# A change to a kernel

A Trainium2 kernel in raw Bass. Each change is traced through the code before it is run; then its result is given, and at the end why.

## The inputs

From the reference program:

~~~python
D_MODEL = 2048
BATCH = 1
SEQ = 256
DEPTH = 1
MEM_LEN = 256
MEM_HEADS = 4
MEM_HEAD_DIM = D_MODEL // MEM_HEADS
BLOCK_Q = 128
SB_HEADS = 8
SB_HEAD_DIM = D_MODEL // 16
SB_WIDTH = SB_HEADS * SB_HEAD_DIM
DIFF_HEADS = 8
DIFF_V_DIM = D_MODEL // 16
DIFF_QK_DIM = DIFF_V_DIM // 2
DIFF_Q_WIDTH = DIFF_HEADS * 2 * DIFF_QK_DIM
DIFF_WIDTH = DIFF_HEADS * DIFF_V_DIM
MIX_WIDTH = SB_WIDTH + DIFF_WIDTH
IN_SPLITS = (SB_WIDTH, SB_WIDTH, SB_WIDTH, DIFF_Q_WIDTH, DIFF_Q_WIDTH, DIFF_WIDTH)
IN_WIDTH = sum(IN_SPLITS)
ROPE_DIM = DIFF_QK_DIM // 4
ROPE_THETA = 500000.0
PEER_HEADS = 8
N_KEYS = 128
N_EXPERTS = N_KEYS * N_KEYS
PEER_TOPK = 16
PEER_QUERY_DIM = 256
PEER_HALF = PEER_QUERY_DIM // 2
PEER_TOKEN_BLOCK = 128
LN_EPS = 1e-5
RMS_EPS = 1e-6
DEEPNORM_ALPHA = (2 * DEPTH) ** 0.25
DEEPNORM_BETA = (8 * DEPTH) ** -0.25
kernel_name = "hybrid_stickbreak_diffattn_peer_deepnorm"
_drawn_inputs = setup_inputs
def setup_inputs(seed: int = 0) -> dict:
    key = jax.random.key(seed)
    ks = jax.random.split(key, 24)
    f32 = jnp.float32
    beta = DEEPNORM_BETA
    nrm = lambda k, shape: jax.random.normal(k, shape, dtype=f32)
    col_scale = jnp.concatenate([jnp.ones((2 * SB_WIDTH,), f32), beta * jnp.ones((SB_WIDTH,), f32),
                                 jnp.ones((2 * DIFF_Q_WIDTH,), f32), beta * jnp.ones((DIFF_WIDTH,), f32)])
    mkv_scale = jnp.concatenate([jnp.ones((D_MODEL,), f32), beta * jnp.ones((D_MODEL,), f32)])
    return {
        "x": nrm(ks[0], (BATCH, SEQ, D_MODEL)),
        "mem": nrm(ks[1], (BATCH, MEM_LEN, D_MODEL)),
        "w_in": nrm(ks[2], (DEPTH, D_MODEL, IN_WIDTH)) * (D_MODEL ** -0.5) * col_scale,
        "sb_norm_gain": 1.0 + 0.02 * nrm(ks[3], (DEPTH, SB_HEADS, SB_HEAD_DIM)),
        "df_lambda": 0.1 * nrm(ks[4], (DEPTH, 4, DIFF_QK_DIM)),
        "df_subln_gain": 1.0 + 0.02 * nrm(ks[5], (DEPTH, DIFF_V_DIM)),
        "w_o": nrm(ks[6], (DEPTH, MIX_WIDTH, D_MODEL)) * (MIX_WIDTH ** -0.5) * beta,
        "ln1_gain": 1.0 + 0.02 * nrm(ks[7], (DEPTH, D_MODEL)),
        "ln1_bias": 0.02 * nrm(ks[8], (DEPTH, D_MODEL)),
        "w_mq": nrm(ks[9], (DEPTH, D_MODEL, D_MODEL)) * (D_MODEL ** -0.5),
        "w_mkv": nrm(ks[10], (DEPTH, D_MODEL, 2 * D_MODEL)) * (D_MODEL ** -0.5) * mkv_scale,
        "w_mo": nrm(ks[11], (DEPTH, D_MODEL, D_MODEL)) * (D_MODEL ** -0.5) * beta,
        "ln2_gain": 1.0 + 0.02 * nrm(ks[12], (DEPTH, D_MODEL)),
        "ln2_bias": 0.02 * nrm(ks[13], (DEPTH, D_MODEL)),
        "w_pq": nrm(ks[14], (DEPTH, D_MODEL, PEER_HEADS * PEER_QUERY_DIM)) * (D_MODEL ** -0.5),
        "peer_sub_keys": nrm(ks[15], (DEPTH, 2, N_KEYS, PEER_HALF)) * (PEER_HALF ** -0.5),
        "peer_u": nrm(ks[16], (DEPTH, N_EXPERTS, D_MODEL)) * (D_MODEL ** -0.5),
        "peer_v": nrm(ks[17], (DEPTH, N_EXPERTS, D_MODEL)) * beta,
        "ln3_gain": 1.0 + 0.02 * nrm(ks[18], (DEPTH, D_MODEL)),
        "ln3_bias": 0.02 * nrm(ks[19], (DEPTH, D_MODEL)),
    }
def setup_inputs(seed=0):
    import zlib
    import numpy as np
    out = dict(_drawn_inputs(seed))
    spreads = {}
    factors = {'df_lambda': 3.234,
     'ln3_gain': 23.036,
     'ln3_bias': 23.541,
     'df_subln_gain': 2.676,
     'sb_norm_gain': 2.927}
    for name, (base, spread) in spreads.items():
        noise = np.random.default_rng([zlib.crc32(name.encode()), seed]).standard_normal(out[name].shape)
        drawn = base * np.exp(spread * noise) if base else spread * noise
        out[name] = __import__('jax').numpy.asarray(drawn.astype(out[name].dtype))
    for name, factor in factors.items():
        out[name] = (out[name] * factor).astype(out[name].dtype)
    return out
~~~

## The kernel

This version passes the check below. Parts that the changes do not touch are left out, as marked.

~~~python
import math
from collections import namedtuple
from contextlib import ExitStack
import concourse.bass as bass
from concourse import mybir
F32 = mybir.dt.float32
F32R = mybir.dt.float32r
U32 = mybir.dt.uint32
ALU = mybir.AluOpType
ACT = mybir.ActivationFunctionType
AX_X = mybir.AxisListType.X
P = 128
BANK = 512
# ... lines 14 to 18 left out
ALPHA = 2.0 ** 0.25
class Steps:
    def __init__(self, eng, sem):
        self.eng, self.sem, self.base, self.n = eng, sem, 0, 0
    def did(self, ins):
        ins.then_inc(self.sem, 1)
        self.n += 1
    def wait(self, but=0):
        self.eng.wait_ge(self.sem, self.base + self.n - but)
    def enter(self, i, per):
        self.start, self.per = self.base + self.n, per
        self.base, self.n = self.start + i * per, 0
    def leave(self, times):
        assert self.n == self.per, (self.n, self.per)
        self.base, self.n = self.start + times * self.per, 0
def layer_program(nc, x, mem, w_in, sb_gain, df_lambda, df_gain, w_o, ln1_g, ln1_b, w_mq, w_mkv,
                  w_mo, ln2_g, ln2_b, w_pq, sub_keys, peer_u, peer_v, ln3_g, ln3_b, rope, out):
    D = x.shape[2]
    NT = x.shape[1] // P
    T = NT * P
    KB = D // P
    SK = 2
    NS = KB // SK
    NP = D // BANK
# ... lines 43 to 51 left out
    SB_SCALE, DF_SCALE, M_SCALE = DH ** -0.5, QD ** -0.5, (D // MH) ** -0.5
# ... lines 53 to 57 left out
    x2_dram = nc.dram_tensor("x2_scratch", (P, NT * D), F32, kind="Internal").ap()
# ... lines 59 to 61 left out
    with ExitStack() as ctx:
        def sb(name, cols, dt=F32):
            return ctx.enter_context(nc.sbuf_tensor(name, [P, cols], dt))
        def sem(name):
            return ctx.enter_context(nc.semaphore(name))
        RC = NT * D
        RAW, SPLIT = 8, 4
        SC = SK * BANK
        base = -(-nc.sbuf_base // 32) * 32
        TEMPS = 5632
        MASKS = 3 * P + T
        arena = sb("arena", 7 * RC + (RAW + 2 * SPLIT) * SC + TEMPS + MASKS + SBW)
        def at(name, col, cols, dt=F32):
            return nc.alloc_sbuf_tensor_at(name, [P, cols], dt, offset=base + 4 * col)
        RING = (RAW + 2 * SPLIT) * SC
        HOME = {n: RING + s * RC for s, n in enumerate((2, 4, 6, 0, 1, 3, 5))}
        TA = RING + 7 * RC
        r0, r1, r2, r3, r4, r5, r6 = [at(f"region{n}", HOME[n], RC) for n in range(7)]
        p0, p1, p3, p4 = [at(f"parts{n}", HOME[n], RC, F32R) for n in (0, 1, 3, 4)]
        ring = at("weight_ring", 0, RING)
        ta = at("temps", TA, TEMPS)
# ... lines 83 to 87 left out
        before, neg_after, neg_ones = [masks[:, n * P:(n + 1) * P] for n in range(3)]
# ... lines 89 to 102 left out
        x1T = coT = x2T = parts(p1, p3)
# ... lines 104 to 106 left out
        z1 = rows(r0)
        x1 = rows(r2)
        df_qk = rows(r3)
        gain_b, bias_b = r4[:, 0:D], r4[:, D:2 * D]
        x_in, mkT, x2 = rows(r5), blocks(r5), rows(r5)
        mem_in, mv, key_scores = rows(r6), rows(r6), rows(r6)
        def slots(r, n, first=0):
# ... lines 114 to 120 left out
        SPREAD = SEARCHES - EARLY - DENSE
        NATIVE = 6 * DENSE
        PER = 18
        PICKED = 16
        GROUPED = P // PICKED
        ET = T - PICKED
# ... lines 127 to 136 left out
        xw = r0
        E = at("experts", 0, NKEY * ET)
# ... lines 139 to 152 left out
        def by_mixed(a):
            return a.rearrange("p (h k q s) -> p h k q s", h=2, q=4, s=32)
        def mixed_parts(q):
            return [(slice((2 * q + n) * T, (2 * q + n + 1) * T), 2 * (q % 2) + n) for n in range(2)]
# ... lines 157 to 161 left out
        small = sb("small", 128)
# ... lines 163 to 172 left out
        k_st = ta[:, 0:512]
        df_st = ta[:, 512:1536].rearrange("p (t q c) -> p t q c", t=NT, q=2)
        ZC = 3 * P
        e_z = [ta[:, 1536 + n * ZC:1536 + (n + 1) * ZC] for n in range(2)]
        sp_z = [ta[:, 2304 + n * ZC:2304 + (n + 1) * ZC] for n in range(2)]
        sb_n = ta[:, 1536:2048].rearrange("p (b c) -> p b c", b=4)
        dfT = [ta[:, 3072 + n * 512:3584 + n * 512] for n in range(2)]
        pT = [ta[:, 3072 + n * 512:3072 + n * 512 + ZC] for n in range(2)]
# ... lines 181 to 187 stand in the diff
        keys_in = ta[:, 0:2 * NKEY]
        Temps = namedtuple("Temps", "sc left cand cand_left hot hot_v val ixf ijf picked top idxf gsum ntop ix pos ij")
        def search_temps(r, c):
            def f(first, cols):
                return r[:, c + first:c + first + cols]
# ... lines 193 to 207 left out
        stats = small[:, 65:113].rearrange("p (t q c) -> p t q c", t=NT, c=6)
        mvar = small[:, 113:117].rearrange("p (t c) -> p t c", t=NT)
        veps, rstd = small[:, 117:119], small[:, 119:121]
        ps = ctx.enter_context(nc.psum_tensor("ps", [P, 8, BANK], F32))
        def bank(b, n=1):
            return ps[:, b:b + n, :].rearrange("p b c -> p (b c)")
        x_landed = [sem(f"x_landed{q}") for q in range(NP)]
        mem_landed, small_landed = sem("mem_landed"), sem("small_landed")
        w_landed = [sem(f"w_landed{s}") for s in range(RAW)]
        hi_ready, lo_ready, w_used = sem("hi_ready"), sem("lo_ready"), sem("w_used")
# ... lines 218 to 224 stand in the diff
        z_ready, dfT_ready, dfT_copied = sem("z_ready"), sem("dfT_ready"), sem("dfT_copied")
        e_ready, sp_ready = sem("e_ready"), sem("sp_ready")
        s_ready, stick_ready = sem("s_ready"), sem("stick_ready")
        smax_ready, p_ready, wexp_in, wexp_out = sem("smax_ready"), sem("p_ready"), sem("wexp_in"), sem("wexp_out")
# ... lines 229 to 233 left out
        var_ready, rstd_ready, x_ready = sem("var_ready"), sem("rstd_ready"), sem("x_ready")
# ... lines 235 to 256 left out
        PS = 2 * NS
# ... lines 258 to 260 left out
        MQ0 = WO0 + NP // 2
        MO0 = MQ0 + NP // 2
        PQ0 = MO0 + NP // 2
        BODIES = SBH // 2
        CREDIT = 2
# ... lines 266 to 269 left out
        def _(sp):
            def load_x(qs):
                for q in qs:
                    cols = slice(q * BANK, (q + 1) * BANK)
                    sp.dma_start(x_in[:, :, cols], x_rows[:, :, cols]).then_inc(x_landed[q], 16)
            def load_pair(w, i, pair, first=False):
                for j in range(PS):
                    if not (first and j < RAW):
                        sp.wait_ge(lo_ready, pair * PS + (j + 1 - RAW))
                    cols = w[0][:, bass.ds(i * 2 * BANK + (j // NS) * BANK, BANK)]
                    src = cols.rearrange("(s k p) n -> s p k n", s=NS, p=P)[j % NS]
                    dst = raw[j % RAW].rearrange("p (k n) -> p k n", k=SK)
                    sp.dma_start(dst, src).then_inc(w_landed[j % RAW], 16)
# ... lines 283 to 286 left out
            sp.dma_start(mem_in, mem_rows).then_inc(mem_landed, 16)
            with sp.Fori(1, IN_PAIRS) as i:
                load_pair(w_in, i, i)
            for w, first_pair in ((w_mkv, MKV0), (w_o, WO0), (w_mq, MQ0), (w_mo, MO0)):
                with sp.Fori(0, w.shape[2] // (2 * BANK)) as i:
                    load_pair(w, i, i + first_pair)
            def load_query_weights(pair, js):
                rows_of = w_pq[0].rearrange("(m q k s) n -> m q s k n", m=2, q=4, k=KB // 2)
                for j in js:
                    sp.wait_ge(lo_ready, (PQ0 + pair) * PS + (j + 1 - RAW))
                    m, k = j % NS // 4, SK * (j % 4)
                    cols = slice((2 * pair + j // NS) * BANK, (2 * pair + j // NS + 1) * BANK)
                    for q in range(4):
# ... lines 300 to 306 stand in the diff
                sp.dma_start(dst, by_mixed(x2[P - PICKED:P, 1, :])[:, c // 4, :, c % 4]).then_inc(spilled, 16)
            load_query_weights(0, range(12, PS))
            load_query_weights(1, range(PS))
            def load_u(i, h, slot):
                src = peer_u[0][bass.ds(i * P, P), h * (D // 2):(h + 1) * (D // 2)]
                src = src.rearrange("(c r) (q x) -> q r c x", c=4, q=4)
                for q in range(4):
                    dst = u_raw[slot][32 * q:32 * q + 32, :].rearrange("p (c x) -> p c x", c=4)
                    sp.dma_start(dst, src[q]).then_inc(u_landed[slot], 16)
            sp.wait_ge(spilled, 16 * 9)
            sp.wait_ge(turned, 32)
            for u in range(US):
                load_u(u // 2, u % 2, u)
            for u in range(US, 8):
                sp.wait_ge(u_turned, u - US + 1)
                load_u(u // 2, u % 2, u % US)
            with sp.Fori(0, (UNITS - 8) // 6 - 0) as n:
                for k in range(6):
                    u = 8 + k
                    sp.wait_ge(u_turned, n * 6 + (u - US + 1))
                    load_u(n * 3 + u // 2, u % 2, u % US)
            for u in range(8 + (UNITS - 8) // 6 * 6, UNITS):
                sp.wait_ge(u_turned, u - US + 1)
                load_u(u // 2, u % 2, u % US)
            def load_gates(i, b):
                sp.dma_start(g_ring[b][:, 0:ET], gates_by_expert[bass.ds(i * P, P), 0:ET]).then_inc(g_landed[b], 16)
            def load_v(i, b, first=False):
                for n in range(2):
                    if first and b == 0:
                        sp.wait_ge(u_turned, UNITS - n)
                    elif not first:
                        sp.wait_ge(v_lo_ready, i * 4 + (2 * n + 2 - 8))
                    sp.dma_start(v_raw[2 * b + n], peer_v[0][bass.ds(i * NKEY, NKEY), n * HALF:(n + 1) * HALF])\
                        .then_inc(v_landed[2 * b + n], 16)
            sp.wait_ge(g_added, NT * PH * TOPK * 16)
# ... lines 342 to 345 left out
            with sp.Fori(1, NKEY // 2) as i:
                for b in range(2):
                    sp.wait_ge(e_scaled, i * 2 + (b - 1))
                    load_gates(i * 2 + b, b)
                    load_v(i * 2 + b, b)
            for n in range(2 * NT):
                t, cols = n // 2, slice(n % 2 * D // 2, (n % 2 + 1) * D // 2)
                sp.wait_ge(y_ready, n + 1)
                sp.dma_start(out_rows[:, t, cols], y_out[:, t, cols]).then_inc(y_stored, 16)
            sp.wait_ge(y_stored, 16 * 2 * NT)
        @block.tensor
        def _(pe):
            def turn(src, group, nth):
                if nth >= 4:
                    pe.wait_ge(turned_taken, nth - 3)
                for k in (2 * group, 2 * group + 1):
                    for t in range(NT):
                        c = (k % 2) * T + t * P
                        m = nc.tensor.transpose(ps[:, 4 + nth % 4, c:c + P], src[:, t, k * P:(k + 1) * P], ident[:, :])
                m.then_inc(turned, 1)
            def slices(kind, js, pair, acts, par, spare):
                b0 = 2 * par
                for j in js:
                    if j % NS == 0:
                        pe.wait_ge(proj_taken, pair * 2 + j // NS + CREDIT - spare)
                    pe.wait_ge(lo_ready, pair * PS + j + 1)
                    hi, lo = w_hi[j % SPLIT], w_lo[j % SPLIT]
                    for k in range(SK):
                        kk = j % NS * SK + k
                        a_hi, a_lo = acts[0][kk], acts[1][kk]
                        first, last = kk == 0, kk == KB - 1
                        if kind == "rows":
                            for t in range(NT):
                                for n, (a, w) in enumerate(((a_hi, hi), (a_hi, lo), (a_lo, hi))):
                                    m = nc.tensor.matmul(ps[:, b0 + t, :], a[:, t * P:(t + 1) * P],
                                                         w[:, k * BANK:(k + 1) * BANK],
                                                         start=first and n == 0, stop=last and n == 2)
                        else:
                            for nb in range(4):
                                for n, (a, w) in enumerate(((a_hi, hi), (a_lo, hi), (a_hi, lo))):
                                    m = nc.tensor.matmul(ps[:, b0 + nb // 2, (nb % 2) * T:(nb % 2 + 1) * T],
                                                         w[:, k * BANK + nb * P:k * BANK + (nb + 1) * P], a,
                                                         start=first and nb % 2 == 0 and n == 0,
                                                         stop=last and nb % 2 == 1 and n == 2,
                                                         skip_group_check=True)
                    m.then_inc(w_used, 1)
            def panel(kind, s, pair, acts):
                slices(kind, range(s * NS, (s + 1) * NS), pair, acts, s, 1)
            def section(kind, first_pair, pairs, acts):
                with pe.Fori(first_pair, first_pair + pairs) as pair:
                    for s in range(2):
                        panel(kind, s, pair, acts)
            def rest_of_pair(pair, acts):
                slices("cols", range(4, NS), pair, acts, 0, 1)
                panel("cols", 1, pair, acts)
# ... lines 401 to 417 left out
            def attention_body(b, kind):
# ... lines 419 to 470 left out
                for hh in range(2):
                    pe.wait_ge(pT_copied, b * 2 + hh + 1 + CREDIT)
# ... lines 473 to 480 left out
                pe.wait_ge(o_normed, b * 2 + 1 + CREDIT)
# ... lines 482 to 484 left out
                slices(kind, range(12, 16), pair, memT, 0, 0)
                pe.wait_ge(o_normed, b * 2 + 2 + CREDIT)
# ... lines 487 to 489 left out
            with pe.Fori(0, BODIES // 2) as b:
                attention_body(b, "cols")
            with pe.Fori(BODIES // 2, BODIES) as b:
                attention_body(b, "rows")
# ... lines 494 to 511 stand in the diff
                for t in range(NT):
                    for kb in range(MB):
                        m = nc.tensor.matmul(ps[:, 4 + h, t * T:(t + 1) * T], cqT[:, h * MB + kb, t * P:(t + 1) * P],
                                             mkT[:, h * MB + kb, :], start=kb == 0, stop=kb == MB - 1)
# ... lines 516 to 533 left out
                m.then_inc(co_ready, 1)
            pe.wait_ge(co_copied, KB // 2)
            section("rows", MO0, NP // 2, coT)
            pe.wait_ge(keys_landed, 16)
            for n in range(2):
# ... lines 539 to 545 stand in the diff
                for t in range(NT):
                    for n in range(4):
                        m = nc.tensor.matmul(ps[:, 4 + 2 * s + t, n * P:(n + 1) * P], pq_st[s][:, n, t * P:(t + 1) * P],
# ... lines 549 to 555 stand in the diff
                key_products(pair, 1)
            def native_unit(i, h, slot, b):
                pe.wait_ge(u_turned, i * 2 + (h + 1))
                for k in range(KB // 2):
                    kk = h * (KB // 2) + k
                    m = nc.tensor.matmul(ps[:, b, 0:ET], u_t[slot][:, k * P:(k + 1) * P], xw[:, kk * T:kk * T + ET],
                                         start=kk == 0, stop=kk == KB - 1)
# ... lines 563 to 586 left out
            done = NATIVE // 2 + SPREAD * PER // 2
# ... lines 588 to 632 left out
        def _(act):
# ... lines 634 to 639 left out
            act.sem_inc(proj_taken, CREDIT)
            act.sem_inc(ks_copied, CREDIT)
            act.sem_inc(oT_copied, CREDIT)
            act.sem_inc(gelu_ready, HELD)
            act.sem_inc(pT_copied, CREDIT)
            def copy_turned(dst, nth, groups):
                for g in groups:
# ... lines 647 to 661 stand in the diff
                    if isinstance(pair, int) and nth > QUERY_LOADS:
                        act.wait_ge(w_landed[j % RAW], QUERY_LOADS * 16 + (nth - QUERY_LOADS) * 64)
                    else:
                        act.wait_ge(w_landed[j % RAW], nth * 16)
                    if not start:
                        act.wait_ge(w_used, pair * PS + (j + 1 - SPLIT))
                    nc.scalar.activation(w_hi[j % SPLIT], raw[j % RAW], ACT.Copy).then_inc(hi_ready, 1)
            def take(kind, dst, col, pair, s, b0):
                act.wait_ge(w_used, pair * PS + (s + 1) * NS)
                if kind == "rows":
                    nc.scalar.activation(dst[:, :, bass.ds(col, BANK)], ps[:, b0:b0 + 2, :],
# ... lines 673 to 681 stand in the diff
                with act.Fori(0, pairs) as i:
                    split_pair(i + first_pair,
                               lambda s: take(kind, dst, (i * 2 + s) * width, i + first_pair, s, 2 * s))
            for n in range(2):
                copy_turned(p0, 0, range(4 * n, 4 * n + 4))
                split_hi(0, range(2 * n, 2 * n + 2), start=True)
            act.wait_ge(roped, 1)
            nc.scalar.activation(lam_e, lam_s, ACT.Exp).then_inc(roped, 1)
            section("cols", r1, 0, 2, 2 * BANK)
# ... lines 691 to 694 left out
            def attention_body(b, kind):
                for hh in range(2):
                    act.wait_ge(dfT_ready, b * 2 + hh + 1)
                    nc.scalar.activation(dfT[hh], ps[:, 4 + hh, :], ACT.Copy).then_inc(dfT_copied, 1)
                pair = b + MKV0
                for hh in range(2):
                    act.wait_ge(z_ready, b * 2 + hh + 1)
                    for dst, src, func, scale in ((e_z[hh], ps[:, 2 + hh, 0:ZC], ACT.Copy, SB_SCALE),
                                                  (sp_z[hh], e_z[hh], ACT.Abs, 1.0), (sp_z[hh], sp_z[hh], ACT.Exp, -1.0)):
                        steps.did(nc.scalar.activation(dst, src, func, scale=scale))
                        steps.wait()
                    nc.scalar.activation(sp_z[hh], sp_z[hh], ACT.Ln, bias=1.0).then_inc(e_ready, 1)
                    split_hi(pair, (4 + 2 * hh, 5 + 2 * hh))
                act.wait_ge(smax_ready, b + 1)
                for hh in range(2):
                    for st in range(2):
# ... lines 711 to 713 left out
                        m = nc.scalar.activation(s_t1[hh][:, st, :], s_t1[hh][:, st, :], ACT.Exp,
                                                 bias=nmx[:, 4 + n:5 + n], scale=DF_SCALE,
# ... lines 716 to 720 left out
                dst, width = (r5, 2 * BANK) if kind == "cols" else (mv, BANK)
# ... lines 722 to 730 left out
                for hh in range(2):
                    act.wait_ge(pT_ready, b * 2 + hh + 1)
                    nc.scalar.activation(pT[hh], ps[:, 4 + hh, 0:ZC], ACT.Copy).then_inc(pT_copied, 1)
# ... lines 734 to 740 left out
                nc.scalar.activation(p1[:, bass.ds(b * 2 * T, 2 * T)], ps[:, 2, :], ACT.Copy).then_inc(oT_hi, 1)
                split_hi(pair, range(16, 19))
                take(kind, dst, i * 2 * width + width, pair, 1, 0)
                split_hi(pair, [19])
                act.wait_ge(oT_ready, b * 2 + 2)
                nc.scalar.activation(p1[:, bass.ds(b * 2 * T + SBH * T, 2 * T)], ps[:, 7, :],
                                     ACT.Copy).then_inc(oT_hi, 1)
            act.preload_act_table_set("natural_log_exp_and_others")
            for first, kind in ((0, "cols"), (BODIES // 2, "rows")):
                with act.Fori(first, first + BODIES // 2) as b:
                    steps.enter(b - first if first else b, 6)
                    attention_body(b, kind)
# ... lines 753 to 760 stand in the diff
                    n = 2 * h + t
                    m = nc.scalar.activation(c_p[:, h, t, :], ps[:, 4 + h, t * T:(t + 1) * T], ACT.Exp,
                                             bias=nmx[:, n:n + 1], scale=M_SCALE, accum_out=dsum[:, n:n + 1])
                m.then_inc(cp_ready, 1)
            for h in range(MH):
                act.wait_ge(cT_ready, h + 1)
                nc.scalar.activation(c_pT[:, h, :, :], ps[:, h, :].rearrange("p (m q) -> p m q", m=NT),
                                     ACT.Copy).then_inc(cT_copied, 1)
            for g in range(KB // 2):
                act.wait_ge(co_ready, g + 1)
                nc.scalar.activation(p1[:, g * 2 * T:(g + 1) * 2 * T], ps[:, 4 + g % 4, :], ACT.Copy)\
                    .then_inc(co_hi, 1)
            for pair in range(MO0, MO0 + NP // 2):
# ... lines 774 to 780 stand in the diff
            def gate_exps(n, tk):
                act.wait_ge(top_ready, n + 1)
                nc.scalar.activation(tk.ntop, tk.top[:, 0:1], ACT.Copy, scale=-1.0).then_inc(ntop_ready, 1)
                act.wait_ge(ntop_ready, n + 1)
                nc.scalar.activation(tk.top, tk.top, ACT.Exp, bias=tk.ntop, accum_out=tk.gsum).then_inc(gexp_ready, 1)
            def gate_shares(n, tk):
                act.wait_ge(gexp_ready, n + 1)
                act.wait_ge(gsum_ready, n + 1)
                nc.scalar.activation(gate_all[:, bass.ds(n * TOPK, TOPK)], tk.top, ACT.Copy, scale=tk.gsum).then_inc(gate_ready, 1)
            for i in range(NP // 2):
                def take_scores(s):
                    act.wait_ge(ks_ready, i * 2 + s + 1)
                    nc.scalar.activation(key_scores[:, :, bass.ds((i * 2 + s) * BANK, BANK)],
                                         ps[:, 4 + 2 * s:6 + 2 * s, :], ACT.Copy).then_inc(ks_copied, 1)
                def take_queries(s):
                    act.wait_ge(w_used, (PQ0 + i) * PS + (s + 1) * NS)
                    if s == 0:
                        act.wait_ge(ks_copied, i * 2 + CREDIT)
# ... lines 799 to 805 stand in the diff
                    copy_scores(0, tk_first, 1)
                    split_hi(PQ0, range(12, 19))
                    take_queries(1)
                    split_hi(PQ0, [19])
# ... lines 810 to 812 left out
                    split_hi(PQ0, range(20, 23))
# ... lines 814 to 825 left out
            def take_hidden(i, b):
                act.wait_ge(u_used, i * 2 + 2)
                nc.scalar.activation(E[:, bass.ds(i * ET, ET)], ps[:, b, 0:ET], ACT.Gelu).then_inc(gelu_ready, 1)
            def unit_hi(u, slot):
                act.wait_ge(u_turned, u + 1)
                nc.scalar.activation(u_hi[slot][:, :], u_t[slot][:, :], ACT.Copy).then_inc(u_hi_ready, 1)
# ... lines 832 to 857 left out
            done = NATIVE + SPREAD * PER
# ... lines 859 to 904 left out
        def _(pool):
# ... lines 906 to 910 left out
            steps.wait()
# ... lines 912 to 923 left out
            steps.wait()
# ... lines 925 to 930 left out
            for n in range(P * T // ZW):
                pool.wait_ge(w_used, 5 * n + 4)
                pool.dma_start(by_part[n], zeros).then_inc(zeroed, 16)
            def power(src, dst, nth):
                pool.wait_ge(ms_ready, nth)
                nc.gpsimd.tensor_tensor(dst, src, nhalf, ALU.pow).then_inc(rms_ready, 1)
# ... lines 937 to 941 left out
            def stage(b):
                nc.gpsimd.tensor_copy(k_st, r1[:, bass.ds(b * 2 * T + SBH * T, 2 * T)]).then_inc(k_staged, 1)
                src = df_qk.rearrange("p t (q c) -> p t q c", q=2)[:, :, :, bass.ds(b * 2 * P, 2 * P)]
# ... lines 945 to 951 left out
            pool.wait_ge(proj_taken, 2 * MKV0 + CREDIT)
            pool.wait_ge(roped, 3)
            stage(0)
            with pool.Fori(0, BODIES - 1) as b:
                attention_body(b)
            powers(BODIES - 1)
            pool.wait_ge(w_used, WO0 * PS)
# ... lines 959 to 965 stand in the diff
                else:
                    for c in range(8):
                        src = b[0].rearrange("(c k s) -> c k s", c=8, s=32)[c]
# ... lines 969 to 980 stand in the diff
                                   sub_keys[0].rearrange("s n d -> n s d")).then_inc(keys_landed, 16)
            def carry_wait():
                pool.sem_inc(waited, 1)
            pool.wait_ge(ks_ready, NP)
            pool.memset(fold, 0.0).then_inc(fold_set, 1)
            pool.wait_ge(fold_set, 1)
            for j in range(4):
                d = slice(32 * j, 32 * j + 32)
                nc.gpsimd.tensor_tensor(fold[d, P - 16:P], ident[d, 32 * j:32 * j + 16], ident[d, 32 * j + 16:32 * j + 32],
                                        ALU.add).then_inc(fold_set, 1)
            pool.wait_ge(fold_set, 5)
            for n in range(NT * PH):
# ... lines 993 to 997 left out
                for j in range(n * TOPK, (n + 1) * TOPK):
                    pool.indirect_dma_start(gates_by_one, bass.IndirectOffsetOnAxis(ap=idx_all[:, j:j + 1], axis=0),
                                            gate_all[:, j:j + 1], None, compute_op=ALU.add).then_inc(g_added, 16)
# ... lines 1001 to 1013 left out
            for c in range(LINES):
# ... lines 1015 to 1018 left out
                pool.indirect_dma_start(lines[c % 3], None, (peer_u if c < PICKED else peer_v)[0],
                                        bass.IndirectOffsetOnAxis(ap=line_of[:, k:k + 1], axis=0)).then_inc(line_landed[c % 3], 16)
# ... lines 1021 to 1023 left out
            for n in range(16):
                t, q = divmod(n, 8)
                pool.wait_ge(e_lo_ready, NKEY - 31 + n)
                src = by_mixed(x2_dram[:, t * D:(t + 1) * D])[:, q // 4, :, q % 4]
                dst = x2_back[:, t, q * T:(q + 1) * T].rearrange("p (k s) -> p k s", s=32)
                pool.dma_start(dst, src).then_inc(x2_landed, 16)
# ... lines 1030 to 1033 left out
        def _(dve):
# ... lines 1035 to 1038 left out
            def turned_lo(dst, nth, groups):
                for g in groups:
                    hi, lo = [r[:, g * 2 * T:(g + 1) * 2 * T] for r in dst]
                    dve.wait_ge(turned_hi, nth + g + 1)
                    nc.vector.tensor_tensor(lo, ps[:, 4 + (nth + g) % 4, :], hi.bitcast(F32),
                                            ALU.subtract).then_inc(turned_taken, 1)
            def split_lo(pair, js):
                for j in js:
                    dve.wait_ge(hi_ready, pair * PS + j + 1)
                    nc.vector.tensor_tensor(w_lo[j % SPLIT], raw[j % RAW], w_hi[j % SPLIT].bitcast(F32),
                                            ALU.subtract).then_inc(lo_ready, 1)
# ... lines 1050 to 1095 left out
            def attention_body(b):
# ... lines 1097 to 1112 left out
                steps.wait()
# ... lines 1114 to 1116 left out
                steps.wait()
                nc.vector.tensor_scalar(nmx, mx, -DF_SCALE, None, ALU.mult).then_inc(smax_ready, 1)
                for hh in range(2):
                    dve.wait_ge(stick_ready, b * 2 + hh + 1)
                    nc.vector.tensor_tensor(e_z[hh], e_z[hh], ps[:, 2 + hh, 0:ZC], ALU.add).then_inc(wexp_in, 1)
# ... lines 1122 to 1128 left out
                for hh in range(2):
                    p2 = (s_t0[:, 2 * hh + 1, :], s_t1[hh][:, 1, :])
                    p1 = (s_t0[:, 2 * hh, :], s_t1[hh][:, 0, :])
# ... lines 1132 to 1134 left out
                    steps.wait()
# ... lines 1136 to 1147 left out
            def mixed_rests(b, kind, src_bank):
                dve.wait_ge(oT_hi, b * 2 + kind + 1)
                nc.vector.tensor_tensor(mixed_lo[:, kind, :, bass.ds(b * T, T)],
                                        ps[:, src_bank, :].rearrange("p (h t) -> p h t", h=2),
                                        p1[:, bass.ds(b * 2 * T + kind * SBH * T, 2 * T)].bitcast(F32)
                                        .rearrange("p (h t) -> p h t", h=2), ALU.subtract).then_inc(oT_copied, 1)
            with dve.Fori(0, BODIES) as b:
                steps.enter(b, 17)
# ... lines 1156 to 1210 stand in the diff
                                              AX_X, ALU.max))
                nc.vector.tensor_scalar(nmx[:, 2 * h:2 * h + 2], mx[:, 2 * h:2 * h + 2], -M_SCALE, None,
                                        ALU.mult).then_inc(cmax_ready, 1)
            for h in range(MH):
                dve.wait_ge(cp_ready, h + 1)
                chain(nc.vector.reciprocal(rsum[:, 2 * h:2 * h + 2], dsum[:, 2 * h:2 * h + 2]))
                for t in range(NT):
                    m = nc.vector.tensor_scalar(c_p[:, h, t, :], c_p[:, h, t, :], rsum[:, 2 * h + t:2 * h + t + 1], None,
                                                ALU.mult)
                m.then_inc(cn_ready, 1)
            for g in range(KB // 2):
                hi, lo = [r[:, g * 2 * T:(g + 1) * 2 * T] for r in (p1, p3)]
# ... lines 1223 to 1229 stand in the diff
                    dve.wait_ge(u_used, u - (US - 1))
                nc.vector.transpose(u_t[slot][:, :].rearrange("p (k c r) -> p c k r", k=KB // 2, c=4),
                                    u_raw[slot][:, :].rearrange("p (c k s) -> p c k s", c=4, k=KB // 2)).then_inc(u_turned, 1)
            def unit_lo(u, slot):
                dve.wait_ge(u_hi_ready, u - (NATIVE - 1))
                nc.vector.tensor_tensor(u_lo[slot][:, :], u_t[slot][:, :], u_hi[slot][:, :].bitcast(F32),
                                        ALU.subtract).then_inc(u_lo_ready, 1)
            def search(n, tk, gap):
# ... lines 1238 to 1283 left out
                steps.did(nc.vector.tensor_reduce(tk.picked, grid(tk.hot_v), AX_X, ALU.add))
                gap(13)
                steps.did(nc.vector.scalar_tensor_tensor(out=tk.idxf, in0=tk.picked[:, 0:16], scalar=float(NKEY),
                                                         in1=tk.picked[:, 16:32], op0=ALU.mult, op1=ALU.add))
                dve.wait_ge(gexp_ready, n + 1)
                nc.vector.reciprocal(tk.gsum, tk.gsum).then_inc(gsum_ready, 1)
                gap(14)
# ... lines 1291 to 1297 stand in the diff
                    if k % 2 == 1:
                        split_lo(PQ0, [13 + 8 * n + k // 2])
                dve.wait_ge(sc_ready, n + 1)
                search(n, tk_first, rest_between)
                split_lo(PQ0, [20 + 8 * n])
            split_lo(PQ0, range(13 + 8 * EARLY, 2 * PS))
# ... lines 1304 to 1306 left out
            for m in range(DENSE):
                def turn_between(k):
                    steps.wait()
# ... lines 1310 to 1322 left out
            def spread_search(m, tk):
# ... lines 1324 to 1326 left out
                search(m + (EARLY + DENSE), tk, lambda k: turn_and_lo(PER - 15 + k, m, steps.wait))
# ... lines 1328 to 1334 left out
            done = NATIVE + SPREAD * PER
# ... lines 1336 to 1344 left out
            def scale(i, b):
                dve.wait_ge(g_landed[b], i // 2 * 16 + 16 if isinstance(i, int) else i * 8 + (16 - 8 * b))
                now = E[:, bass.ds(i * ET, ET)]
# ... lines 1348 to 1454 left out
~~~

## The check

Each version is built for the chip and then run in the instruction-level simulator with its race detector on. The run must end, and the outputs must be finite and agree with the reference within bounds. A version can fail by a data race, a semaphore race, a deadlock, NaN or inf, wrong values, a read of memory that it has not written, or a refusal by the build. The simulator fills memory that was never written with NaN and refuses most reads of bytes that still belong to an earlier tile.

## Change 1, to the kernel above

~~~diff
--- before.py
+++ after.py
@@ -181,7 +181,6 @@
         s_t0 = ta[:, 4096:4608].rearrange("p (b c) -> p b c", b=4)
         df_n = ta[:, 4096:4608].rearrange("p (b c) -> p b c", b=4)
         s_t1 = [ta[:, 4608 + n * 512:5120 + n * 512].rearrange("p (s c) -> p s c", s=2) for n in range(2)]
-        whole = [ta[:, 2048 + n * 512:2560 + n * 512] for n in range(4)]
         c_p = ta[:, 0:MH * NT * T].rearrange("p (h t m) -> p h t m", h=MH, t=NT)
         c_pT = ta[:, 2048:4096].rearrange("p (h m q) -> p h m q", h=MH, m=NT)
         pq_st = [r2[:, s * 1024:1024 + s * 1024].rearrange("p (b t) -> p b t", b=4) for s in range(2)]
@@ -218,7 +217,7 @@
         pool_step, dve_step, act_step = sem("pool_step"), sem("dve_step"), sem("act_step")
         consts_ready = sem("consts_ready")
         turned, turned_hi, turned_taken = sem("turned"), sem("turned_hi"), sem("turned_taken")
-        turned_lo_ready = sem("turned_lo_ready")
+        xw_copied = sem("xw_copied")
         proj_taken = sem("proj_taken")
         roped = sem("roped")
         k_staged, df_staged = sem("k_staged"), sem("df_staged")
@@ -300,7 +299,7 @@
                         dst = raw[j % RAW][32 * q:32 * q + 32, :].rearrange("p (k n) -> p k n", k=SK)
                         sp.dma_start(dst, rows_of[m][q][:, k:k + SK, cols]).then_inc(w_landed[j % RAW], 16)
             load_query_weights(0, range(12))
-            sp.wait_ge(x_ready, 2 * NP)
+            sp.wait_ge(x_ready, 16)
             sp.dma_start(x2_dram, r5[:, :]).then_inc(spilled, 16)
             for c in range(8):
                 dst = picked_dram.rearrange("t (c k s) -> t c k s", c=8, s=32)[:, c]
@@ -494,18 +493,22 @@
             pe.wait_ge(oT_copied, 2 * BODIES + CREDIT)
             pe.wait_ge(proj_taken, 2 * WO0 + CREDIT)
             section("rows", WO0, NP // 2, mixedT)
-            def turn_norm(src, nth, first_chunk, pair, acts, chunks):
+            def turn_norm(src, nth, done, pair, acts):
+                def turn_group(g):
+                    pe.wait_ge(x_ready, done + g + 1)
+                    if done and g >= 4:
+                        pe.wait_ge(xw_copied, g - 3)
+                    turn(src, g, nth + g)
+                turn_group(0)
                 for g in range(8):
-                    if g % chunks == 0:
-                        pe.wait_ge(x_ready, first_chunk + g // 2 + chunks // 2)
-                    turn(src, g, nth + g)
-                    if g in (3, 7):
-                        pe.wait_ge(turned_lo_ready, nth - 16 + g // 2 + 1)
-                        slices("cols", range(g // 2 - 1, g // 2 + 1), pair, acts, 0, 1)
-                pe.wait_ge(turned_taken, nth + 8)
-                pe.wait_ge(turned_lo_ready, nth - 8)
-            turn_norm(x1, 16, 0, MQ0, x1T, 2)
-            rest_of_pair(MQ0, x1T)
+                    if g == 0:
+                        turn_group(1)
+                    pe.wait_ge(turned_taken, nth + g + 1)
+                    slices("cols", [g], pair, acts, 0, 1)
+                    if g + 2 < 8:
+                        turn_group(g + 2)
+            turn_norm(x1, 16, 0, MQ0, x1T)
+            panel("cols", 1, MQ0, x1T)
             section("cols", MQ0 + 1, NP // 2 - 1, x1T)
             pe.wait_ge(proj_taken, 2 * MO0 + CREDIT)
             for h in range(MH):
@@ -539,7 +542,7 @@
                 m = nc.tensor.transpose(ps[:, 7, n * P:(n + 1) * P], keys_in[:, n * NKEY:(n + 1) * NKEY], ident[:, :])
             m.then_inc(keysT_ready, 1)
             pe.wait_ge(keysT_copied, 1)
-            turn_norm(x2, 24, 4, PQ0, x2T, 4)
+            turn_norm(x2, 24, 8, PQ0, x2T)
             def key_products(pair, s):
                 pe.wait_ge(proj_taken, pair * 2 + s + 1 + CREDIT)
                 pe.wait_ge(ks_copied, pair * 2 + s - 2 * PQ0 + CREDIT - 1)
@@ -549,7 +552,8 @@
                                              keysT[:, (n % 2) * NKEY:(n % 2 + 1) * NKEY], start=True, stop=True)
                 m.then_inc(ks_ready, 1)
             for pair in range(PQ0, PQ0 + NP // 2):
-                slices("cols", range(4 if pair == PQ0 else 0, NS), pair, x2T, 0, 1)
+                if pair > PQ0:
+                    slices("cols", range(NS), pair, x2T, 0, 1)
                 slices("cols", range(8, 10), pair, x2T, 1, 1)
                 key_products(pair, 0)
                 slices("cols", range(10, 16), pair, x2T, 1, 1)
@@ -647,15 +651,21 @@
                     act.wait_ge(turned, nth + g + 1)
                     nc.scalar.activation(dst[:, g * 2 * T:(g + 1) * 2 * T], ps[:, 4 + (nth + g) % 4, :],
                                          ACT.Copy).then_inc(turned_hi, 1)
-            def copy_turned_whole(dst, nth, whole_of):
+            def copy_turned_norm(nth, pair, whole=None):
+                def copy_whole(g):
+                    act.wait_ge(turned_taken, nth + g + 1)
+                    nc.scalar.activation(whole[:, g * 2 * T:(g + 1) * 2 * T], ps[:, 4 + g % 4, :], ACT.Copy)\
+                        .then_inc(xw_copied, 1)
                 for g in range(8):
                     act.wait_ge(turned, nth + g + 1)
-                    nc.scalar.activation(dst[:, g * 2 * T:(g + 1) * 2 * T], ps[:, 4 + g % 4, :], ACT.Copy)\
+                    nc.scalar.activation(p1[:, g * 2 * T:(g + 1) * 2 * T], ps[:, 4 + g % 4, :], ACT.Copy)\
                         .then_inc(turned_hi, 1)
-                    if whole_of is whole and g >= 4:
-                        act.wait_ge(turned_lo_ready, g - 3)
-                    nc.scalar.activation(whole_of[g % len(whole_of)], ps[:, 4 + g % 4, :], ACT.Copy)\
-                        .then_inc(turned_taken, 1)
+                    if whole is not None and g > 0:
+                        copy_whole(g - 1)
+                    if 2 <= g < 6:
+                        split_hi(pair, [g + 2])
+                if whole is not None:
+                    copy_whole(7)
             def split_hi(pair, js, start=False):
                 for j in js:
                     nth = pair * (PS // RAW) + j // RAW + 1
@@ -673,9 +683,9 @@
                                          ACT.Copy).then_inc(proj_taken, 1)
                 else:
                     nc.scalar.activation(dst[:, bass.ds(col, 2 * BANK)], bank(b0, 2), ACT.Copy).then_inc(proj_taken, 1)
-            def split_pair(pair, take_panel=lambda s: None):
+            def split_pair(pair, take_panel=lambda s: None, first=4):
                 for s in range(2):
-                    split_hi(pair, range(4 + 8 * s, 11 + 8 * s))
+                    split_hi(pair, range(first if s == 0 else 12, 11 + 8 * s))
                     take_panel(s)
                     split_hi(pair, [11 + 8 * s])
             def section(kind, dst, first_pair, pairs, width=BANK):
@@ -753,8 +763,10 @@
                 steps.leave(BODIES // 2)
             with act.Fori(WO0, WO0 + NP // 2) as pair:
                 split_pair(pair)
-            copy_turned_whole(p1, 16, whole)
-            section("cols", r0, MQ0, NP // 2, 2 * BANK)
+            copy_turned_norm(16, MQ0)
+            for i in range(NP // 2):
+                split_pair(i + MQ0, lambda s: take("cols", r0, (i * 2 + s) * 2 * BANK, i + MQ0, s, 2 * s),
+                           first=4 if i else 8)
             for h in range(MH):
                 act.wait_ge(cmax_ready, h + 1)
                 for t in range(NT):
@@ -774,7 +786,7 @@
                 split_pair(pair)
             act.wait_ge(keysT_ready, 1)
             nc.scalar.activation(keysT[:, :], ps[:, 7, 0:2 * NKEY], ACT.Copy).then_inc(keysT_copied, 1)
-            copy_turned_whole(p1, 24, [xw[:, g * 2 * T:(g + 1) * 2 * T] for g in range(8)])
+            copy_turned_norm(24, PQ0, xw)
             def copy_scores(n, tk, panels=NP):
                 act.wait_ge(ks_copied, panels + CREDIT)
                 nc.scalar.activation(tk.sc, r6[:, bass.ds(n * 2 * NKEY, 2 * NKEY)], ACT.Copy).then_inc(sc_ready, 1)
@@ -799,7 +811,7 @@
                     nc.scalar.activation(pq_st[s].rearrange("p b t -> p (b t)"), bank(2 * s, 2),
                                          ACT.Copy).then_inc(proj_taken, 1)
                 if i == 0:
-                    split_hi(PQ0, range(4, 11))
+                    split_hi(PQ0, range(8, 11))
                     take_queries(0)
                     split_hi(PQ0, [11])
                     take_scores(0)
@@ -959,7 +971,7 @@
             pool.dma_start(z1, x_rows).then_inc(z_landed, 16)
             for n, (g, b) in enumerate(((ln1_g, ln1_b), (ln2_g, ln2_b))):
                 if n:
-                    pool.wait_ge(x_ready, 4 * n)
+                    pool.wait_ge(x_ready, 8 * n)
                 pool.dma_start(gain_b, g[0].partition_broadcast(P)).then_inc(gb_landed, 16)
                 if n == 0:
                     pool.dma_start(bias_b, b[0].partition_broadcast(P)).then_inc(gb_landed, 16)
@@ -969,12 +981,6 @@
                         pool.dma_start(by_mixed(bias_b)[:, c // 4, :, c % 4], src.partition_broadcast(P)).then_inc(gb_landed, 16)
                 pool.wait_ge(var_ready, n + 1)
                 nc.gpsimd.tensor_tensor(rstd, veps, nhalf[:, 0:NT], ALU.pow).then_inc(rstd_ready, 1)
-                for g in range(8):
-                    hi, lo = [r[:, g * 2 * T:(g + 1) * 2 * T] for r in (p1, p3)]
-                    pool.wait_ge(turned_hi, (n + 2) * 8 + g + 1)
-                    pool.wait_ge(turned_taken, (n + 2) * 8 + g + 1)
-                    src = xw[:, g * 2 * T:(g + 1) * 2 * T] if n else whole[g % 4]
-                    nc.gpsimd.tensor_tensor(lo, src, hi.bitcast(F32), ALU.subtract).then_inc(turned_lo_ready, 1)
                 if n == 0:
                     pool.wait_ge(cT_ready, MH)
                     pool.dma_start(keys_in.rearrange("p (s d) -> p s d", s=2),
@@ -1156,55 +1162,69 @@
                 attention_body(b)
             steps.leave(BODIES)
             def residual(z, x_old, first_pair):
-                with dve.Fori(0, NP // 2) as i:
-                    steps.enter(i, 2)
-                    for s in range(2):
-                        q = i * 2 + s
-                        cols = bass.ds(q * BANK, BANK)
-                        split_lo(i + first_pair, range(4 + 8 * s, 11 + 8 * s))
-                        dve.wait_ge(w_used, (i + first_pair) * PS + (s + 1) * NS)
-                        nc.vector.scalar_tensor_tensor(out=z[:, :, cols], in0=x_old[:, :, cols], scalar=ALPHA,
-                                                       in1=ps[:, 2 * s:2 * s + 2, :], op0=ALU.mult,
-                                                       op1=ALU.add).then_inc(proj_taken, 1)
-                        split_lo(i + first_pair, [11 + 8 * s])
-                        dve.wait_ge(proj_taken, i * 2 + (2 * first_pair + s + 1 + CREDIT))
-                        for t in range(NT):
-                            m = nc.vector.bn_stats(small[:, bass.ds(q * 6 + (65 + t * NP * 6), 6)], z[:, t, cols])
-                        steps.did(m)
-                steps.leave(NP // 2)
-            def norm(z, dst, nth):
-                steps.wait()
+                for q in range(NP):
+                    pair, s = first_pair + q // 2, q % 2
+                    cols = slice(q * BANK, (q + 1) * BANK)
+                    split_lo(pair, range(4 + 8 * s, 11 + 8 * s))
+                    dve.wait_ge(w_used, pair * PS + (s + 1) * NS)
+                    for t in range(NT):
+                        m = nc.vector.scalar_tensor_tensor(out=z[:, t, cols], in0=x_old[:, t, cols], scalar=ALPHA,
+                                                           in1=ps[:, 2 * s + t, :], op0=ALU.mult, op1=ALU.add)
+                        if t == NT - 1:
+                            m.then_inc(proj_taken, 1)
+                        else:
+                            steps.did(m)
+                    if q < NP - 1:
+                        split_lo(pair, [11 + 8 * s])
+                    steps.wait()
+                    for t in range(NT):
+                        if t == NT - 1:
+                            dve.wait_ge(proj_taken, q + (2 * first_pair + 1 + CREDIT))
+                        steps.did(nc.vector.bn_stats(stats[:, t, q, :], z[:, t, cols]))
+            def norm(z, dst, nth, turned_before, pair):
                 for t in range(NT):
+                    steps.wait(but=NT - 1 - t if t < NT - 1 else 1)
                     steps.did(nc.vector.bn_aggr(mvar[:, t, :], stats[:, t].rearrange("p q c -> p (q c)")))
                 steps.wait()
                 nc.vector.tensor_scalar(veps, mvar[:, :, 1], LN_EPS, None, ALU.add).then_inc(var_ready, 1)
                 dve.wait_ge(gb_landed, (32, 32 + 16 + 128)[nth])
-                for q in range(NP):
-                    cols = slice(q * BANK, (q + 1) * BANK)
+                def pieces(a, g):
+                    if not nth:
+                        return [a[:, g * T:(g + 1) * T]]
+                    by_block = a.rearrange("p (h q k s) -> p h k q s", h=2, q=4, s=32)
+                    return [by_block[:, g // 4, 2 * (g % 4) + n] for n in range(2)]
+                def out_pieces(a, g):
+                    if not nth:
+                        return [a[:, g * T:(g + 1) * T]]
+                    return [a[:, (2 * g + n) * P:(2 * g + n + 1) * P].rearrange("p (q s) -> p q s", q=4) for n in range(2)]
+                def normalize(g):
                     for t in range(NT):
-                        for c, mixed in mixed_parts(q) if nth else [(cols, None)]:
-                            out, z_in, gain = dst[:, t, cols], z[:, t, c], gain_b[:, c]
-                            if nth:
-                                out = by_mixed(dst[:, t])[:, q // 2, :, mixed]
-                                z_in, gain = [a.rearrange("p (k s) -> p k s", k=KB // 2) for a in (z_in, gain)]
-                            m = nc.vector.scalar_tensor_tensor(out=out, in0=z_in, scalar=mvar[:, t, 0:1], in1=gain,
+                        for o, i, gain in zip(out_pieces(dst[:, t], g), pieces(z[:, t], g), pieces(gain_b, g)):
+                            m = nc.vector.scalar_tensor_tensor(out=o, in0=i, scalar=mvar[:, t, 0:1], in1=gain,
                                                                op0=ALU.subtract, op1=ALU.mult)
                         steps.did(m)
-                    if q == 0:
+                    if g == 0:
                         dve.wait_ge(rstd_ready, nth + 1)
                     for t in range(NT):
                         steps.wait(but=NT - 1 - t)
-                        now, bias = dst[:, t, cols], bias_b[:, cols]
-                        if nth:
-                            now, bias = [by_mixed(a)[:, q // 2, :, 2 * (q % 2):2 * (q % 2) + 2] for a in (dst[:, t], bias_b)]
+                        now, bias = [a[:, g * T:(g + 1) * T] for a in (dst[:, t], bias_b)]
                         m = nc.vector.scalar_tensor_tensor(out=now, in0=now, scalar=rstd[:, t:t + 1], in1=bias,
                                                            op0=ALU.mult, op1=ALU.add)
                     m.then_inc(x_ready, 1)
+                normalize(0)
+                for g in range(8):
+                    if g < 7:
+                        normalize(g + 1)
+                    turned_lo((p1, p3), turned_before, [g])
+                    if g == 0:
+                        split_lo(pair - 1, [PS + 3])
+                    if 3 <= g < 7:
+                        split_lo(pair, [g + 1])
             dve.wait_ge(z_landed, 16)
             residual(z1, z1, WO0)
-            norm(z1, x1, 0)
-            with dve.Fori(MQ0, MQ0 + NP // 2) as pair:
-                split_lo(pair, range(4, 20))
+            norm(z1, x1, 0, 16, MQ0)
+            split_lo(MQ0, range(8, 20))
+            split_lo(MQ0 + 1, range(4, 20))
             for h in range(MH):
                 dve.wait_ge(cs_ready, h + 1)
                 chain(nc.vector.tensor_reduce(mx[:, 2 * h:2 * h + 2], ps[:, 4 + h, :].rearrange("p (t m) -> p t m", t=NT),
@@ -1223,7 +1243,7 @@
                 dve.wait_ge(co_hi, g + 1)
                 nc.vector.tensor_tensor(lo, ps[:, 4 + g % 4, :], hi.bitcast(F32), ALU.subtract).then_inc(co_copied, 1)
             residual(x1, x1, MO0)
-            norm(x1, x2, 1)
+            norm(x1, x2, 1, 24, PQ0)
             def turn_unit(u, slot, nth, held=True):
                 dve.wait_ge(u_landed[slot], nth * 64)
                 if held:
@@ -1291,7 +1311,7 @@
                 nc.vector.tensor_scalar(idx_all[:, bass.ds(n * TOPK, TOPK)], tk.idxf, float(T), token[:, bass.ds(n, 1)],
                                         ALU.mult, ALU.add).then_inc(idx_ready, 1)
             GROUPS = 13
-            split_lo(PQ0, range(4, 13))
+            split_lo(PQ0, range(8, 13))
             for n in range(EARLY):
                 def rest_between(k):
                     steps.wait()
~~~

### Trace

1. The hunks in order.
   - Temps: `whole` (ta columns 2048 to 4095) goes.
   - Semaphores: `turned_lo_ready` goes and `xw_copied` is new.
   - SP: the spill wait becomes `x_ready` 16.
   - PE: `turn_norm` interleaves transposes (banks 4 to 7) with slices 0 to 7 (banks 0 and 1), and the MQ0 and PQ0 tails change.
   - ACT: `copy_turned_norm` makes the hi copies, the xw copies and splits 4 to 7. `split_pair` gains `first`, the MQ0 section is unrolled, and the PQ0 split starts at 8.
   - Pool: the wait becomes `x_ready` 8n, and the eight low-part subtractions are removed.
   - DVE: `residual` is unrolled, and `norm` works in eight groups and makes the low parts itself.

2. Constants: NT=2, T=256, KB=16, NS=8, PS=16, NP=4, RAW=8, SPLIT=4. One pair has slices 0 to 15, and the splitters run to j=19, so the next pair's slices 0 to 3 are split beforehand.

3. Does `x_ready` still count correctly? `normalize(g)` increments it once, on the last `t`, giving 8 per norm and 16 in all. PE waits for `done + g + 1`, which is 1..8 and then 9..16. Pool waits for 8 before overwriting `gain_b` and `bias_b`, and SP waits for 16 before reading r5. All are DVE increments at the end of the group, so the counts agree.

4. Does the group own the columns that PE turns? `turn(src, g)` reads blocks 2g and 2g+1, columns 256g to 256g+255. Norm 0 writes exactly that slice. For norm 1 the old map sent source (h q k s) to destination (h k q s). The new `by_block[:, g // 4, 2 * (g % 4) + n]` picks h=g//4 and k=2(g%4)+n, shape [P,4,32]. The destination block is 2g+n = 8h+k, viewed as (q s). For g=5, n=1: h=1, k=3, block 11 = 8+3. Gain uses the same pieces. Bias was loaded in mixed layout, so the plain slice matches. The values are the same as before.

5. Same-engine dependences inside `normalize`: the Trainium skill's VectorE page says the drain does not make a same-engine read-after-write safe. After both `did` calls, t=0 waits with `but=1` and t=1 with `but=0`. Where a row has two pieces, the counted one is the second, and the engine's queue is strict FIFO. `rstd_ready` is awaited at g=0. Covered.

6. `residual`: row 0's sum gets `steps.did` and row 1's gets `proj_taken`. `steps.wait()` covers row 0. Row 1 waits for `q + (2 * first_pair + 1 + CREDIT)`; q=0 gives the first increment of the section and q=3 the fourth. Can ACT's increments meet it? PE waits for all earlier ones before `section("rows", ...)`, and ACT's next take needs `w_used` of slice 7 of the following pair, after the norm. No.

7. Aggregation: for t=0, `but=1` leaves out only the last `bn_stats` (t=1, q=3). For t=1, `but=1` leaves out only the t=0 `bn_aggr`. Then a full wait precedes `veps`. Both inputs are complete.

8. Is each weight slice split exactly once and in order? Residual omits only q=3's `[19]`, and `norm` does it at g=0 as `split_lo(pair - 1, [PS + 3])`. Groups 3 to 6 do 4 to 7. Then come `range(8, 20)` for MQ0 and `range(8, 13)` for PQ0. ACT does 4 to 7 at g=2..5, then `first=8` for MQ0 or `range(8, 11)` for PQ0. `hi_ready` and `lo_ready` stay sequential.

9. Deadlock question, run by hand.
   - PE order: turn0, turn1, slice0, turn2, slice1, turn3, slice2, turn4, slice3, turn5, slice4, turn6, slice5, turn7, slice6, slice7.
   - Slice0 needs `turned_taken` nth+1, from ACT hi 0 then DVE low 0.
   - ACT at g=2 splits j=4 and needs `w_used` pair*16+1, slice0, which does not need ACT g=2.
   - Slice3 needs the deferred split, done at DVE g=0.
   - Slice4 needs `lo_ready` pair*16+5, DVE g=3 after ACT g=2.
   - ACT g=5 needs turn5 after slice3 and splits j=7 against slice3.
   - DVE g=6 needs turn6 after slice4, then low j=7 from ACT g=5.
   - Slice7 needs low 7, and low group 7 from turn7 after slice5. No cycle.

10. Do the weights arrive? For PQ0, SP loads j=0..11 before the `x_ready` 16 wait. Load j=11 needs `lo_ready` PQ0*16+4, the deferred split. Nothing within the norm needs j≥8, so SP's wait is not circular.

11. PSUM banks 4 to 7: the Trainium skill's PSUM page warns that any two engines on one bank and quadrant collide, reads included.
    - ACT's hi copy of group g comes first, DVE waits for `turned_hi` nth+g+1, and ACT's `copy_whole(g)` waits for `turned_taken` nth+g+1.
    - PE's turn4 into bank 4 needs `turned_taken` nth+1, and for norm 1 also `xw_copied` 1. Turn7 needs `xw_copied` 4.
    - ACT reaches `copy_whole(g-1)` at trip g, so `xw_copied` 4 comes at ACT g=4, which needs turn4 only.
    - `copy_whole(7)` reads bank 7 with no direct PE wait on it. PE's next bank 4 to 7 writes are in `key_products`, behind `proj_taken` from `take_queries(0)`, a later ACT instruction on a FIFO queue. Ordered.

12. Is p1 or p3 overwritten while mixedT or coT is read? The first hi copy follows turn0, behind the rows section in PE's in-order matmuls, and the first low write follows that copy. r0 takes cqT only after slice7, beyond all z1 reads. `pq_st` in r2 likewise waits for `w_used` PQ0*16+8, after the x1 reads. xw overwrites r0 after attention.

13. PE reads xw in `native_unit` long after `proj_taken` from ACT, so all eight ACT copies precede it. `lo` lands in p3 as F32R, as in the earlier `turned_lo` use. The MQ0 take has integer columns, as `bass.ds` has in unrolled `load_u`, and the lambda is called within its own trip.

14. Pool's removed waits guarded only its subtractions. `keys_in` still waits for `cT_ready`, and the gain load for `x_ready` 8. `gb_landed` 32 and 176 are unchanged. The hidden lines cannot be checked for leftover uses of the removed names.

15. Weighing: no printed step leaves a fault. The riskiest new access is ACT's late xw copy from a bank that DVE has just read and PE will reuse; the `turned_taken` wait and `pe.wait_ge(xw_copied, g - 3)` close it. The forecast is a pass.

Verdict before the run: it passes the check (chance of passing: 87 in 100).

### Result

The version passed the check. It also gave the right result on a Trainium2 chip.

## Why change 1 passed

A near version failed with a data race:

~~~text
PsumBankConflict: PSUM bank conflict (core 0): DVE READ(ps) and the earlier Activation READ(ps) both use PSUM bank 4, partitions 0-31, and nothing orders them: the earlier instruction is Activation instruction #464 and engine DVE is only synchronized with Activation instructions through #463.
Prior Instruction I-8154 : ACT Activation out=[dt.float32@region0_49_set:[[4096, 128], [1, 512]]] in=[dt.float32@ps_set+2048:[[4096, 128], [1, 512]], 0, 1, 0] func=ActivationFunctionType.Copy  update:S[xw_copied]++1
[cut]
~~~

From that version to this one:

~~~diff
--- before.py
+++ after.py
@@ -653,13 +653,18 @@
                                          ACT.Copy).then_inc(turned_hi, 1)
             def copy_turned_norm(nth, pair, whole=None):
+                def copy_whole(g):
+                    act.wait_ge(turned_taken, nth + g + 1)
+                    nc.scalar.activation(whole[:, g * 2 * T:(g + 1) * 2 * T], ps[:, 4 + g % 4, :], ACT.Copy)\
+                        .then_inc(xw_copied, 1)
                 for g in range(8):
                     act.wait_ge(turned, nth + g + 1)
                     nc.scalar.activation(p1[:, g * 2 * T:(g + 1) * 2 * T], ps[:, 4 + g % 4, :], ACT.Copy)\
                         .then_inc(turned_hi, 1)
-                    if whole is not None:
-                        nc.scalar.activation(whole[:, g * 2 * T:(g + 1) * 2 * T], ps[:, 4 + g % 4, :], ACT.Copy)\
-                            .then_inc(xw_copied, 1)
+                    if whole is not None and g > 0:
+                        copy_whole(g - 1)
                     if 2 <= g < 6:
                         split_hi(pair, [g + 2])
+                if whole is not None:
+                    copy_whole(7)
             def split_hi(pair, js, start=False):
                 for j in js:
~~~

The riskiest place is PSUM banks 4 to 7, where each transposed group is read three times: ACT's hi copy, DVE's subtraction and, in the second norm, ACT's copy into `xw`. The Trainium skill's PSUM page gives the rule: two engines on one bank and quadrant collide, reads against reads included.

In this version, DVE's `turned_lo` waits for `turned_hi`, so the hi copy is over. `copy_whole(g)` first does `act.wait_ge(turned_taken, nth + g + 1)`, so DVE's read is over too. PE's turn of group g+4 then waits for `turned_taken` and, when `done` is set, for `xw_copied`.

The near version issued the `xw` copy straight after the hi copy, with no `turned_taken` wait. The message shows that pair. I-8154 is Activation #464, reading `ps_set+2048` (float 2048, bank 4) into the start of region0, which is group 0 of `xw`. DVE was synchronized only through #463, likely the hi copy whose `turned_hi` it awaits. The added wait is what orders them. Per the skill page that collision would also raise an error and corrupt reads on the chip (not run); the present version gave the right result there.

The trace in hindsight. Step 11 decided it: it found the read against read hazard and the `turned_taken` wait that closes it. One phrase there is false: "which needs turn4 only". At trip 4, `copy_whole(3)` also waits for `turned_taken` nth+4, DVE's low part of group 3, and trips 2 and 3 split j=4 and 5 behind `w_used` pair*16+1 and +2. Those need turn3, slice0 and slice1, all before turn7 on PE, so no cycle results. The pass settles step 14's doubt about unseen uses of the removed names. Step 12's order for `xw` over r0 rests partly on left-out attention lines, and step 13's on left-out lines before the `native_unit` calls.

To carry over. When a change moves a low-part subtraction to another engine while a third copy reads the same PSUM bank, check that the two readers are ordered by a wait as well as the writer, since two engines' reads of one bank and quadrant collide.
